# A change to a kernel

A Trainium2 kernel in Tile. Each change is traced through the code before it is run; then its result is given, and at the end why.

## The inputs

From the reference program:

~~~python
D_MODEL = 1024
BATCH = 1
SEQ = 256
DEPTH = 2
D_MIX = D_MODEL
DIFF_HEADS = 4
DIFF_HD = 32
DIL_HEADS = 4
DIL_HD = 64
DIL_PATTERNS = ((128, 1), (512, 4), (2048, 16))
MLA_HEADS = 4
MLA_Q_LORA = 384
MLA_KV_LORA = 128
MLA_NOPE = 64
MLA_ROPE = 32
MLA_V = 64
ROPE_THETA = 10000.0
SWA_HEADS = 4
SWA_KV_HEADS = 2
SWA_HD = 64
SWA_WINDOW = 128
Q_BLOCK = 128
BAND_BLOCK = 128
D_FF = 2816
N_EXPERTS = 8
TOP_K = 2
D_FF_EXPERT = 3584
MOE_BLOCK = 256
RMS_EPS = 1e-6
NEG_INF = -1e30
N_ALIBI = DIFF_HEADS + DIL_HEADS + SWA_HEADS
IN_WIDTHS = (
    DIFF_HEADS * 2 * DIFF_HD, DIFF_HEADS * 2 * DIFF_HD, DIFF_HEADS * 2 * DIFF_HD,
    DIL_HEADS * DIL_HD, DIL_HEADS * DIL_HD, DIL_HEADS * DIL_HD,
    MLA_Q_LORA, MLA_KV_LORA, MLA_ROPE,
    SWA_HEADS * SWA_HD, SWA_KV_HEADS * SWA_HD, SWA_KV_HEADS * SWA_HD,
)
IN_COLS = 2592
kernel_name = 'hybrid_parallel_heads_diff_dilated_mla_swa_moe'
_drawn_inputs = setup_inputs
def setup_inputs(seed: int = 0) -> dict:
    key = jax.random.key(seed)
    ks = jax.random.split(key, 24)
    n_dense = (DEPTH + 1) // 2
    n_moe = DEPTH // 2
    nrm = lambda k, shape, sc: jax.random.normal(k, shape, jnp.float32) * sc
    gain = lambda k, shape: 1.0 + 0.02 * jax.random.normal(k, shape, jnp.float32)
    return {
        'x': nrm(ks[0], (BATCH, SEQ, D_MODEL), 1.0),
        'attn_norm': gain(ks[1], (DEPTH, D_MODEL)),
        'w_in': nrm(ks[2], (DEPTH, D_MODEL, IN_COLS), D_MODEL ** -0.5),
        'w_out': nrm(ks[3], (DEPTH, D_MIX, D_MODEL), D_MIX ** -0.5),
        'diff_lambda': nrm(ks[4], (DEPTH, 4, DIFF_HD), 0.1),
        'diff_subln': gain(ks[5], (DEPTH, 2 * DIFF_HD)),
        'mla_q_norm': gain(ks[6], (DEPTH, MLA_Q_LORA)),
        'mla_w_uq': nrm(ks[7], (DEPTH, MLA_Q_LORA, MLA_HEADS * (MLA_NOPE + MLA_ROPE)), MLA_Q_LORA ** -0.5),
        'mla_kv_norm': gain(ks[8], (DEPTH, MLA_KV_LORA)),
        'mla_w_ukv': nrm(ks[9], (DEPTH, MLA_KV_LORA, MLA_HEADS * (MLA_NOPE + MLA_V)), MLA_KV_LORA ** -0.5),
        'swa_sinks': nrm(ks[10], (DEPTH, SWA_HEADS), 0.5),
        'ffn_norm': gain(ks[11], (DEPTH, D_MODEL)),
        'ffn_w1': nrm(ks[12], (n_dense, D_MODEL, D_FF), D_MODEL ** -0.5),
        'ffn_w3': nrm(ks[13], (n_dense, D_MODEL, D_FF), D_MODEL ** -0.5),
        'ffn_w2': nrm(ks[14], (n_dense, D_FF, D_MODEL), D_FF ** -0.5),
        'moe_router': nrm(ks[15], (n_moe, D_MODEL, N_EXPERTS), D_MODEL ** -0.5),
        'moe_w1': nrm(ks[16], (n_moe, N_EXPERTS, D_MODEL, D_FF_EXPERT), D_MODEL ** -0.5),
        'moe_w3': nrm(ks[17], (n_moe, N_EXPERTS, D_MODEL, D_FF_EXPERT), D_MODEL ** -0.5),
        'moe_w2': nrm(ks[18], (n_moe, N_EXPERTS, D_FF_EXPERT, D_MODEL), D_FF_EXPERT ** -0.5),
        'final_norm': gain(ks[19], (D_MODEL,)),
    }
def setup_inputs(seed=0):
    import zlib
    import numpy as np
    out = dict(_drawn_inputs(seed))
    spreads = {}
    factors = {'mla_q_norm': 8.0, 'mla_kv_norm': 2.954, 'final_norm': 2.841}
    for name, (base, spread) in spreads.items():
        noise = np.random.default_rng([zlib.crc32(name.encode()), seed]).standard_normal(out[name].shape)
        drawn = base * np.exp(spread * noise) if base else spread * noise
        out[name] = jnp.asarray(drawn.astype(out[name].dtype))
    for name, factor in factors.items():
        out[name] = (out[name] * factor).astype(out[name].dtype)
    return out
~~~

## The kernel

This version passes the check below. Parts that the changes do not touch are left out, as marked.

~~~python
import math
from contextlib import ExitStack
import numpy as np
import concourse.bass as bass
import concourse.tile as tile
from concourse import mybir
from concourse._compat import with_exitstack
import concourse._compat as _compat
def _quiet(msg, *args, **kwargs):
    pass
_compat.warn_once_per_call_stack = _quiet
_compat.log.warn_once_per_call_stack = _quiet
# ... lines 13 to 24 left out
S = 256
D = 1024
KC = 8
DFF = 2816
NF0 = DFF // 128
E = 8
FE = 3584
NJ = FE // 512
EPS = 1e-6
NEG = -1e30
UNIT = 2048
PIECE = 1024
CFG = (6, 6, 5)
# ... lines 38 to 43 stand in the diff
    k = w.shape[0] // 128
    return w.reshape(k, 128, w.shape[1])[:, :, cols].transpose(1, 0, 2)
SEQ = ("cq", "dq", "dk", "lat", "va", "up", "*0", "vb", "lq", "lk", "*1", "*2", "sq", "sk", "*3")
def _t1_units():
    kinds = {"cq": [[1024]] * 4, "va": [[832, 832]] * 2, "vb": [[1024, 1024]], "up": [[768, 896]],
             "sk": [[1024]]}
    units = []
    for l in range(2):
        for k in SEQ:
            if k[0] != "*" and k != "lat":
                units += kinds.get(k, [[1024, 1024]])
# ... lines 55 to 58 left out
def _pack_t1(w_in, w_out, w_uq, w_ukv, w1, w3, w2):
    sizes = [n for u in _t1_units() for n in u]
    units = [sum(u) for u in _t1_units()]
# ... lines 62 to 64 left out
    for i, u in enumerate(_t1_units()):
        o = 0
        for n in u:
            where.append((i, o, n))
            o += n
    done = [0]
    def put(p):
        i, o, n = where[done[0]]
        assert p.size == 128 * n, (p.shape, n)
        out[starts[i]:starts[i + 1]].reshape(128, units[i])[:, o:o + n] = p.reshape(128, n)
        done[0] += 1
    r = np.arange
    for l in range(2):
        w = w_in[l]
        wo = w_out[l].reshape(8, 128, D).transpose(1, 0, 2)
        for k in SEQ:
            if k == "cq":
# ... lines 82 to 106 left out
        groups = [int(k[1]) for k in SEQ if k[0] == "*"]
# ... lines 108 to 140 left out
def _consts():
# ... lines 142 to 144 left out
    causal = np.where(dist >= 0, 0.0, NEG)
# ... lines 146 to 149 left out
    bias = [np.where(dist >= 0, -s * dist, NEG) for s in sa]
# ... lines 151 to 156 left out
    rope = np.concatenate([cos, cos, -sin, sin], axis=2).reshape(128, 128)
    att = np.concatenate([causal] + bias + [rope], axis=1).astype(np.float32)
# ... lines 159 to 165 left out
class Stream:
# ... lines 167 to 173 left out
        self.slots = list(slots)
        self.n_raw = self.n_split = self.n_get = 0
        self.raw, self.hl = {}, {}
# ... lines 177 to 182 left out
    def widen(self, slots):
        self.slots += slots
        self.load_to(len(self.units) - 1)
# ... lines 186 to 193 left out
    def split_to(self, p):
        nc = self.nc
        while self.n_split <= min(p, len(self.pieces) - 1):
            i, o, n = self.pieces[self.n_split]
            self.load_to(i)
            raw = self.raw[i][0][:, o:o + n]
            h = self.h_pool.tile([128, PIECE], F32R, name="wh")
            l = self.l_pool.tile([128, PIECE], F32R, name="wl")
            nc.scalar.activation(h[:, :n], raw, AF.Copy)
            nc.vector.tensor_sub(l[:, :n], raw, h[:, :n].bitcast(F32))
            self.hl[self.n_split] = (h[:, :n], l[:, :n])
            self.n_split += 1
            if o + n == sum(self.units[i][1]):
                self.slots.append(self.raw.pop(i)[1])
                self.load_to(len(self.units) - 1)
    def get(self):
        p = self.n_get
        self.n_get += 1
        self.split_to(p + self.ahead)
        due = [fn for n, fn in self.later if n <= self.n_get]
        self.later = [v for v in self.later if v[0] > self.n_get]
        for fn in due:
            fn()
        return self.hl.pop(p)
@with_exitstack
def trunk(ctx, tc, a, out, stop=None):
    nc = tc.nc
    pe, dve, act, pool = nc.tensor, nc.vector, nc.scalar, nc.gpsimd
    RAW, NHL, AHEAD = CFG
    rawp = ctx.enter_context(tc.tile_pool(name="rawp", bufs=RAW, reuse_waits="tile"))
    hp = ctx.enter_context(tc.tile_pool(name="hp", bufs=NHL, reuse_waits="tile"))
    lp = ctx.enter_context(tc.tile_pool(name="lp", bufs=NHL, reuse_waits="tile"))
    com = ctx.enter_context(tc.tile_pool(name="com", bufs=1, reuse_waits="tile"))
    big = ctx.enter_context(tc.tile_pool(name="big", bufs=1, side="right", reuse_waits="tile"))
    tr = ctx.enter_context(ExitStack())
    trp = tr.enter_context(tc.tile_pool(name="trunk", bufs=1, side="right", reuse_waits="tile"))
    def raw_slot():
        return rawp.tile([128, UNIT], F32, name="raw")
    def big_slot(tag):
        return lambda: big.tile([128, UNIT], F32, name="raw", tag=tag)
# ... lines 234 to 254 left out
    st = Stream(nc, (hp, lp), units, AHEAD, [raw_slot] * RAW)
# ... lines 256 to 263 left out
    ident, iota = cst[:, 0:128], cst[:, 128:256]
# ... lines 265 to 274 left out
    sink_v = par[:, 384:392].rearrange("p (l h) -> p l h", l=2)
    lam = trp.tile([128, 8], F32, name="lam")
    lam_s = trp.tile([128, 2, 2, 32], F32, name="lam_s")
    neg_lam = trp.tile([128, 2], F32, name="neg_lam")
    neg_sink = trp.tile([128, 2, 4], F32, name="neg_sink")
# ... lines 280 to 283 left out
    def small_setup():
        pool.dma_start(par, bcast(P_LAM, P_FIN - P_LAM))
        for l in range(2):
            for m in range(2):
                dve.tensor_mul(lam_s[:, l, m, :], lam_v[:, l, 2 * m, :], lam_v[:, l, 2 * m + 1, :])
            dve.tensor_scalar(subln[:, l, :], sub_v[:, l, :], 1.0 - lam_init[l], None, op0=ALU.mult)
        dve.tensor_reduce(lam[:, 0:4].rearrange("p (l m) -> p l m", l=2), lam_s, AX, ALU.add)
        act.activation(lam[:, 4:8], lam[:, 0:4], AF.Exp)
        for l in range(2):
            dve.tensor_sub(neg_lam[:, l:l + 1], lam[:, 5 + 2 * l:6 + 2 * l], lam[:, 4 + 2 * l:5 + 2 * l])
            dve.tensor_scalar(neg_lam[:, l:l + 1], neg_lam[:, l:l + 1], -lam_init[l], None, op0=ALU.add)
        dve.tensor_scalar(neg_sink, sink_v, -1.0, None, op0=ALU.mult)
    def rsqrt(ss, n, cols):
        m = com.tile([128, 8], F32, name="rs_m", bufs=4)
        r = com.tile([128, 8], F32, name="rs_r", bufs=4)
        ns = n if isinstance(n, list) else [n]
        w = cols // len(ns)
        for i, v in enumerate(ns):
            dve.tensor_scalar(m[:, w * i:w * i + w], ss[:, w * i:w * i + w], 1.0 / v, EPS, op0=ALU.mult, op1=ALU.add)
        pool.tensor_tensor(r[:, :cols], m[:, :cols], half[:, :cols], op=ALU.pow)
        return r
    def mm3(o, lh, ll, rh, rl, start, stop, **kw):
        pe.matmul(o, lh, rh, start=start, stop=False, **kw)
        pe.matmul(o, lh, rl, start=False, stop=False, **kw)
        pe.matmul(o, ll, rh, start=False, stop=stop, **kw)
    def split_evac(h, l, src):
        act.activation(h, src, AF.Copy)
        dve.tensor_sub(l, src, h.bitcast(F32))
    def tok(v, t):
        return v[:, 128 * t:128 * t + 128]
    xh = big.tile([128, KC, S], F32R, name="xh", tag="xh")
    xl = big.tile([128, KC, S], F32R, name="xl", tag="xl")
    Rrow = trp.tile([128, S], F32, name="Rrow")
    ssum = trp.tile([128, S], F32, name="ssum")
    def enter(g, b, delta=None):
        c2 = slice(2 * b, 2 * b + 2)
        if delta is not None:
            dve.tensor_add(xT[:, c2], delta, xT[:, c2])
        for i in (2 * b, 2 * b + 1) if g is not None else ():
            act.activation(xh[:, i], xT[:, i], AF.Copy, scale=gains[:, g, i:i + 1])
            dve.scalar_tensor_tensor(xl[:, i], xT[:, i], gains[:, g, i:i + 1], xh[:, i].bitcast(F32),
                                     op0=ALU.mult, op1=ALU.subtract)
        if g is None:
            return
        sq = trp.tile([128, 2, S], F32, name="sqx", bufs=1)
        act.activation(sq, xT[:, c2], AF.Square)
        if b == 0:
            pool.tensor_add(ssum, sq[:, 0], sq[:, 1])
# ... lines 332 to 347 stand in the diff
        for c in chunks:
            for i, (h, lo) in enumerate(zip(rh, rl)):
                o = acc[c // 2][:, 256 * (c % 2):256 * (c % 2) + 256]
                wsl = (slice(None), i, slice(128 * (c - chunks[0]), 128 * (c - chunks[0]) + 128))
                s0 = first and i == 0 and c % 2 == 0
                s1 = last and i == len(rh) - 1 and c % 2 == 1
                pe.matmul(o, wh[wsl], h, start=s0, stop=False, skip_group_check=True)
                pe.matmul(o, wh[wsl], lo, start=False, stop=False, skip_group_check=True)
                pe.matmul(o, wl[wsl], h, start=False, stop=s1, skip_group_check=True)
    psx = ctx.enter_context(ExitStack())
    ps = psx.enter_context(tc.tile_pool(name="ps", bufs=1, space=PSUM, reuse_waits="tile"))
    bankA, bankB, bankC = banks(ps, "A", 4), banks(ps, "B", 3), banks(ps, "C", 1)
    groups = [int(k[1]) for k in SEQ if k[0] == "*"]
    def layer(l):
        at = ExitStack()
        ap = at.enter_context(tc.tile_pool(name=f"att{l}", bufs=1, side="right", reuse_waits="tile"))
        acc, b3, pob = bankA, bankB, bankC
        ac = ap.tile([128, N_ATT], F32, name="ac")
# ... lines 366 to 375 stand in the diff
                for t in range(2):
                    for k in range(nk):
# ... lines 378 to 411 stand in the diff
                r = rsqrt(ss, [384, 128], 2)
                dve.tensor_scalar(r[:, 0:2], r[:, 0:2], rs[:, t:t + 1], None, op0=ALU.mult)
# ... lines 414 to 490 stand in the diff
                dve.tensor_tensor_reduce(s[:, sl], bank[:, sl], bias(i), -1.0, init(i), ALU.add, ALU.min,
                                         nm[:, i:i + 1])
            for i in range(2):
                sl = slice(i * w, i * w + w)
                act.activation(e[:, sl], s[:, sl], AF.Exp, bias=nm[:, i:i + 1], scale=-1.0,
                               accum_out=den[:, i:i + 1])
            return e[:, :2 * w].rearrange("p (i k) -> p i k", i=2), nm
        def transposed(ev, kb):
            n = 2 * kb
            p = b3()
            for i in range(n):
                pe.transpose(p[:, 128 * i:128 * i + 128],
                             ev[:, i // kb, 128 * (i % kb):128 * (i % kb) + 128], ident)
# ... lines 504 to 515 stand in the diff
            for c in range(2):
# ... lines 517 to 583 stand in the diff
            pe.matmul(o, tok(v["lq"][r0:r0 + 64, h // 2], t), v["lk"][r0:r0 + 64, h // 2, :w], start=True, stop=True)
        def s_mla(o, h, t, w):
            pe.matmul(o, tok(v["mqT"][:, h], t), v["mkT"][:, h, :w], start=True, stop=True)
# ... lines 587 to 626 stand in the diff
            mm = bankB
            rt = fp.tile([128, KC, E], F32, name="rt")
            tri = fp.tile([128, 128], F32, name="tri")
            pool.dma_start(rt, a["router"])
            pool.dma_start(tri, a["cst"][:, 320:448])
            dve.tensor_mul(rg, rt, gains[:, 3, :, None].to_broadcast([128, KC, E]))
            dve.tensor_copy(trib, tri)
            py = [bankA() for b in range(4)]
            hid = {}
            def g1(f):
                p = mm()
                for i in range(2):
                    h, lo = st.get()
                    hv, lv = (w.rearrange("p (k n) -> p k n", n=128) for w in (h, lo))
                    o = p[:, 256 * i:256 * i + 256]
                    for k in range(KC):
                        pe.matmul(o, hv[:, k], xh[:, k], start=k == 0, stop=False)
# ... lines 644 to 650 stand in the diff
                tl = fp.tile([128, S], F32R, name="tl", bufs=4)
                dve.tensor_mul(gu, p.rearrange("p (i t) -> p i t", i=2), Rrow[:, None, :].to_broadcast([128, 2, S]))
                act.activation(sg, gu[:, 0], AF.Silu)
                dve.tensor_mul(sg, gu[:, 1], sg)
                act.activation(th, sg, AF.Copy)
                dve.tensor_sub(tl, sg, th.bitcast(F32))
                hid[f] = (th, tl)
            def g2(f):
                h, lo = st.get()
                th, tl = hid.pop(f)
                accumulate(py, h[:, None, :], lo[:, None, :], [th], [tl], [f], range(KC), f == 0, f == NF0 - 1)
# ... lines 662 to 668 left out
            for b in range(4):
                enter(1, b, py[b].rearrange("p (c t) -> p c t", c=2))
    def moe():
        tr.close()
        mp = ctx.enter_context(tc.tile_pool(name="moe", bufs=1, reuse_waits="tile"))
        nat = [[bankA() for q in range(2)] for t in range(2)]
        xnh = [mp.tile([128, D], F32R, name=f"xnh{t}") for t in range(2)]
        xnl = [mp.tile([128, D], F32R, name=f"xnl{t}") for t in range(2)]
        lT = mp.tile([E, S], F32, name="lT", tag="hd")
        pl = bankB()
        def natural(q):
            for k in range(4 * q, 4 * q + 4):
                for t in range(2):
                    pe.transpose(nat[t][q][:, 128 * (k % 4):128 * (k % 4) + 128], tok(xT[:, k], t), ident)
            for t in range(2):
                act.activation(xnh[t][:, 512 * q:512 * q + 512], nat[t][q], AF.Copy)
        def rest(q):
            sl = slice(512 * q, 512 * q + 512)
# ... lines 687 to 690 left out
        for k in range(KC):
# ... lines 692 to 713 left out
        bank = bankB()
# ... lines 715 to 738 left out
        rs = rsqrt(ss, D, 2)
# ... lines 740 to 748 left out
        def gates():
            for t in range(2):
                dve.tensor_scalar(lg[:, t], lg[:, t], rs[:, t:t + 1], None, op0=ALU.mult)
            gm = mp.tile([128, 2, 2], F32, name="gmx")
# ... lines 753 to 760 left out
        ps = ctx.enter_context(tc.tile_pool(name="psm", bufs=1, space=PSUM, reuse_waits="tile"))
        acc = banks(ps, "acc", 4)
        mm = banks(ps, "mm", 2)
# ... lines 764 to 833 left out
        def experts(half, st):
            G, Y, YS, HT, TT = {}, {}, {}, {}, {}
            st.ahead = MAHEAD
            def products(e, p, extra):
                for s in range(4):
                    h, lo = st.get()
                    hv, lv = (v.rearrange("p (k n) -> p k n", n=512) for v in (h, lo))
# ... lines 841 to 871 left out
            def g2(e, j, extra):
                if j == 0:
                    Y[e] = [mm(), mm()]
                for i in range(4):
                    h, lo = st.get()
# ... lines 877 to 913 left out
            for i, (e, j) in enumerate(steps):
# ... lines 915 to 922 left out
                if e + 1 < E and j == 2:
                    st.defer(1, later(prepare, e + 1))
                if e + 1 < E and j == 3:
                    for q in range(2):
                        ks = list(range(4 * q, 4 * q + 4))
                        b[2 * q] = [later(lambda ks: (G[e + 1].gather(ks, tp),
                                                      st.defer(1, later(G[e + 1].gathered, ks))), ks)]
                if e + 1 < E and j == 4:
                    b[0] = [lambda: (G[e + 1].back(), st.defer(1, G[e + 1].backed))]
                if i == len(steps) - 1:
                    st.ahead = TAHEAD
# ... lines 934 to 938 left out
            yh = mp.tile([128, D], F32R, name="yh")
            yl = mp.tile([128, D], F32R, name="yl")
            YS[E - 1] = yh, yl
            def half_in(c):
                st.split_to(len(st.pieces) - 1)
                sl = slice(512 * c, 512 * c + 512)
                split_evac(yh[:, sl], yl[:, sl], Y[E - 1][c])
                fin.gains(c)
            def half_out(c):
                scatter(E - 1, c, [0, 1], 0)
                st.flush()
# ... lines 950 to 952 left out
            half_out(1)
        experts(0, st)
        cnt = nc.values_load(cmaxi[0:1, 0:1], min_val=0, max_val=S)
        with tc.If(cnt > 128):
            dve.tensor_scalar(pos, pos, -128.0, None, op0=ALU.add)
            st2 = Stream(nc, (hp, lp), units[n_t1:], AHEAD, [raw_slot] * RAW)
            st2.load_to(RAW - 1)
# ... lines 960 to 968 stand in the diff
    pool.dma_start(gfin, a["par"][P_FIN:P_FIN + D].rearrange("(c n) -> c n", n=128))
    rg = com.tile([128, KC, E], F32, name="rg")
    trib = com.tile([128, 128], BF, name="trib")
    onesb = com.tile([128, 128], BF, name="onesb")
    pool.memset(onesb, 1.0)
# ... lines 974 to 980 stand in the diff
        moe()
_NAMES = ['x', 'attn_norm', 'w_in', 'w_out', 'diff_lambda', 'diff_subln', 'mla_q_norm', 'mla_w_uq', 'mla_kv_norm',
          'mla_w_ukv', 'swa_sinks', 'ffn_norm', 'ffn_w1', 'ffn_w3', 'ffn_w2', 'moe_router', 'moe_w1', 'moe_w3',
          'moe_w2', 'final_norm']
def host_arrays(v):
    par = np.empty(N_PAR, np.float32)
    for l in range(2):
# ... lines 988 to 992 left out
    par[P_FIN:P_FIN + D] = v['final_norm']
    gains = np.concatenate([v['attn_norm'], v['ffn_norm']], axis=0)
    att, cst = _consts()
    return {
        "xT": np.ascontiguousarray(v['x'].reshape(S, KC, 128).transpose(2, 1, 0)),
        "gains": np.ascontiguousarray(gains.reshape(4, KC, 128).transpose(2, 0, 1)),
        "wt1": _pack_t1(v['w_in'], v['w_out'], v['mla_w_uq'], v['mla_w_ukv'], v['ffn_w1'], v['ffn_w3'], v['ffn_w2']),
        "wmoe": _pack_moe(v['moe_w1'][0], v['moe_w3'][0], v['moe_w2'][0]),
        "router": np.ascontiguousarray(v['moe_router'][0].reshape(KC, 128, E).transpose(1, 0, 2)),
        "par": par,
        "att": att,
        "cst": cst,
    }
def kernel(**inputs):
# ... lines 1007 to 1012 left out
    out = nc.dram_tensor("out", (S, D), F32, kind="ExternalOutput").ap()
# ... lines 1014 to 1016 left out
    return r.results[0]["out"].reshape(1, S, D)
~~~

## The check

Each version is built for the chip and then run in the instruction-level simulator with its race detector on. The run must end, and the outputs must be finite and agree with the reference within bounds. A version can fail by a data race, a semaphore race, a deadlock, NaN or inf, wrong values, a read of memory that it has not written, or a refusal by the build. The simulator fills memory that was never written with NaN and refuses most reads of bytes that still belong to an earlier tile. Tile gives a tile its slot at its first write; tiles of one tag take their slots in the order in which the code first writes them, while other ready work may be reordered; a deadlock over slots is found when the kernel is built. The race detector takes semaphore waits and drains, with what follows from them, as order. Queue order serves between TensorE's matmuls and transposes, except in the row-tile case below; on another engine it does not order a compute instruction's write after an earlier compute instruction's read, whatever the distance. It also counts as data races, when nothing orders them, two engines on one PSUM bank and 32-partition quadrant, reads included; two matmuls from different row tiles of one tiling mode into one bank and quadrant; and two Pool instructions in which different Q7 cores both read or both write the same 16 partitions, the cores being counted from each operand's start partition. A wait on an engine's compute instruction covers its earlier compute instructions. Most reads of SBUF or PSUM bytes last written under another tensor's name are refused, padding included.

## Change 1, to the kernel above

~~~diff
--- before.py
+++ after.py
@@ -38,6 +38,7 @@
 MAHEAD = 5
 TAHEAD = 2
 SMALL = 2
+DRAIN = 3
 C_QA, C_KA, C_VA, C_QB, C_KB, C_VB, C_CQ, C_CKV, C_KPE, C_QD, C_KD, C_VD = (
     0, 256, 512, 768, 1024, 1280, 1536, 1920, 2048, 2080, 2336, 2464)
 def _chunks(w, cols):
@@ -332,16 +333,16 @@
         else:
             pool.tensor_add(ssum, ssum, sq[:, 0])
             pool.tensor_add(ssum, ssum, sq[:, 1])
-    def rstd(bank):
+    def rstd_col(bank):
         p = bank()
         for t in range(2):
             pe.matmul(p[:, t:t + 1], tok(ssum, t), ones, start=True, stop=True)
-        rs = rsqrt(p[:, 0:2], D, 2)
+        return rsqrt(p[:, 0:2], D, 2)
+    def rstd_row(bank, rs):
         p = bank()
         for t in range(2):
             pe.transpose(p[:, 128 * t:128 * t + 128], rs[:, t:t + 1].to_broadcast([128, 128]), ident)
         act.activation(Rrow, p[:, :S], AF.Copy)
-        return rs
     def banks(pl, tag, bufs):
         return lambda: pl.tile([128, 512], F32, name=tag, bufs=bufs)
     def accumulate(acc, wh, wl, rh, rl, kcs, chunks, first, last):
@@ -366,10 +367,16 @@
         causal = ac[:, 0:256]
         table = ac[:, 256:3328].rearrange("p (h k) -> p h k", h=12)
         rope = ac[:, 3328:3456].rearrange("p (t k) -> p t k", t=2)
-        gm = ap.tile([128, 512], F32, name="gm")
-        def proj_nat(nk, n):
-            outs = [acc()[:, :n] for t in range(2)]
-            for i in range(KC // nk):
+        gm = ap.tile([128, 512], F32, name="gm", tag="pT", bufs=2)
+        v = {}
+        parts = []
+        def add(us, fn, ready=None, fresh=False):
+            parts.append((us, fn, ready, fresh))
+        def proj_nat(nk, n, done):
+            outs = []
+            def piece(i):
+                if i == 0:
+                    outs.extend(acc()[:, :n] for t in range(2))
                 h, lo = st.get()
                 hv = h.rearrange("p (k n) -> p k n", n=n)
                 lv = lo.rearrange("p (k n) -> p k n", n=n)
@@ -378,34 +385,39 @@
                         kk = nk * i + k
                         mm3(outs[t], tok(xh[:, kk], t), tok(xl[:, kk], t), hv[:, k], lv[:, k],
                             kk == 0, kk == KC - 1)
-            return outs
-        def proj_T(n_tiles, scale, name):
-            p = acc()
-            for i in range(n_tiles):
+            for i in range(KC // nk):
+                add(nk * n / 400, lambda i=i: piece(i))
+            add(0, lambda: done(outs))
+        def proj_T(name, scale=1.0, n_tiles=2, ready=None):
+            box = []
+            def piece(i):
+                if i == 0:
+                    box.append(acc())
                 h, lo = st.get()
-                hv, lv = (v.rearrange("p (k n) -> p k n", n=128) for v in (h, lo))
-                o = p[:, 256 * i:256 * i + 256]
+                hv, lv = (w.rearrange("p (k n) -> p k n", n=128) for w in (h, lo))
+                o = box[0][:, 256 * i:256 * i + 256]
                 for k in range(KC):
                     pe.matmul(o, hv[:, k], xh[:, k], start=k == 0, stop=False)
                     pe.matmul(o, hv[:, k], xl[:, k], start=False, stop=False)
                     pe.matmul(o, lv[:, k], xh[:, k], start=False, stop=k == KC - 1)
-            d = ap.tile([128, 2, 256], F32, name=name, tag="qk", bufs=4)
-            dve.scalar_tensor_tensor(d[:, :n_tiles], p[:, :256 * n_tiles].rearrange("p (i t) -> p i t", t=256), scale,
-                                     Rrow[:, None, :].to_broadcast([128, n_tiles, S]), op0=ALU.mult, op1=ALU.mult)
-            return d
-        v = {}
-        rs = None
-        def p_cq():
-            nonlocal rs
-            v["c"] = []
-            ps2 = proj_nat(2, 512)
-            rs = rstd(b3)
+            def done():
+                d = ap.tile([128, 2, 256], F32, name=name, tag="qk", bufs=4)
+                dve.scalar_tensor_tensor(d[:, :n_tiles],
+                                         box[0][:, :256 * n_tiles].rearrange("p (i t) -> p i t", t=256), scale,
+                                         Rrow[:, None, :].to_broadcast([128, n_tiles, S]), op0=ALU.mult, op1=ALU.mult)
+                v[name] = d
+            for i in range(n_tiles):
+                add(2.6, lambda i=i: piece(i), ready)
+            add(0, done)
+        def set_rs():
+            v["rs"] = rstd_col(b3)
             nc.sync.dma_start(gm, bcast(P_QKV + 512 * l, 512))
             nc.sync.dma_start(ac, a["att"])
-            if l == 0:
-                small_setup()
-            for t, p in enumerate(ps2):
-                c = ap.tile([128, 512], F32, name="cqn", tag="e", bufs=3)
+        def done_c(outs):
+            rs = v["rs"]
+            v["c"] = []
+            for t, p in enumerate(outs):
+                c = ap.tile([128, 512], F32, name="cqn", tag="e", bufs=4)
                 ss = ap.tile([128, 2], F32, name="mss", bufs=2)
                 act.activation(c[:, :384], p[:, :384], AF.Square, scale=rs[:, t:t + 1], accum_out=ss[:, 0:1])
                 act.activation(c[:, 384:], p[:, 384:], AF.Square, scale=rs[:, t:t + 1], accum_out=ss[:, 1:2])
@@ -414,77 +426,126 @@
                 dve.scalar_tensor_tensor(c[:, :384], p[:, :384], r[:, 0:1], gm[:, :384], op0=ALU.mult, op1=ALU.mult)
                 dve.scalar_tensor_tensor(c[:, 384:], p[:, 384:], r[:, 1:2], gm[:, 384:], op0=ALU.mult, op1=ALU.mult)
                 v["c"].append(c)
-        def p_va():
+        def done_va(outs):
             v["kpe"], v["va"], v["vd"] = [], [], []
-            for t, p in enumerate(proj_nat(2, 416)):
+            for t, p in enumerate(outs):
                 kv = ap.tile([128, 416], F32, name="va", bufs=2)
-                act.activation(kv, p, AF.Copy, scale=rs[:, t:t + 1])
+                act.activation(kv, p, AF.Copy, scale=v["rs"][:, t:t + 1])
                 v["kpe"].append(kv[:, 0:32])
                 v["va"].append(kv[:, 32:288])
                 v["vd"].append(kv[:, 288:416])
-        def p_vb():
+        def done_vb(outs):
             v["vb"] = []
-            for t, p in enumerate(proj_nat(4, 256)):
+            for t, p in enumerate(outs):
                 vb = ap.tile([128, 256], F32, name="vb", bufs=2)
-                act.activation(vb, p, AF.Copy, scale=rs[:, t:t + 1])
+                act.activation(vb, p, AF.Copy, scale=v["rs"][:, t:t + 1])
                 v["vb"].append(vb)
-        def p_lat():
-            v["cT"] = []
-            for t in range(2):
-                p = b3()
-                for c in range(4):
-                    pe.transpose(p[:, 128 * c:128 * c + 128], v["c"][t][:, 128 * c:128 * c + 128], ident)
-                ch = ap.tile([128, 4, 128], F32R, name="cTh", tag="pT", bufs=2)
-                cl = ap.tile([128, 4, 128], F32R, name="cTl", tag="s", bufs=2)
-                split_evac(ch, cl, p.rearrange("p (c t) -> p c t", c=4))
-                v["cT"].append((ch, cl))
+        def lat(t):
+            p = b3()
+            for c in range(4):
+                pe.transpose(p[:, 128 * c:128 * c + 128], v["c"][t][:, 128 * c:128 * c + 128], ident)
+            ch = ap.tile([128, 4, 128], F32R, name="cTh", tag="pT", bufs=2)
+            cl = ap.tile([128, 4, 128], F32R, name="cTl", tag="s", bufs=2)
+            split_evac(ch, cl, p.rearrange("p (c t) -> p c t", c=4))
+            v["cT", t] = ch, cl
         def bc(x, n=4):
             return x[:, None, :].to_broadcast([128, n, x.shape[-1]])
-        def p_up():
+        def up(t):
+            if t == 0:
+                v["upw"] = st.get(), st.get()
+                v["vm"], v["mqk"] = [], []
+            (h, lo), (h2, lo2) = v["upw"]
+            ch, cl = v["cT", t]
+            pq, pk = acc(), acc()
+            for c in range(3):
+                wh, wl = (h, lo) if c < 2 else (h2, lo2)
+                o = 384 * (c % 2)
+                mm3(pq[:, :384], ch[:, c], cl[:, c], wh[:, o:o + 384], wl[:, o:o + 384], c == 0, c == 2)
+            mm3(pk, ch[:, 3], cl[:, 3], h2[:, 384:896], lo2[:, 384:896], True, True)
+            q_ = ap.tile([128, 4, 96], F32, name="mq", bufs=2)
+            k_ = ap.tile([128, 4, 96], F32, name="mk", bufs=1)
+            v_ = ap.tile([128, 4, 64], F32, name="vm", bufs=2)
+            t1 = ap.tile([128, 4, 32], F32, name="ropet", bufs=2)
+            qv = pq[:, :384].rearrange("p (h d) -> p h d", h=4)
+            kv = pk.rearrange("p (h d) -> p h d", h=4)
+            rt = rope[:, t]
+            t2 = ap.tile([128, 64], F32, name="ropek", bufs=2)
+            kpe = v["kpe"][t]
+            dve.tensor_mul(t2[:, 0:32], kpe, rt[:, 0:32])
+            dve.tensor_mul(t2[:, 32:48], kpe[:, 16:32], rt[:, 32:48])
+            dve.tensor_mul(t2[:, 48:64], kpe[:, 0:16], rt[:, 48:64])
+            dve.tensor_add(k_[:, :, 64:96], bc(t2[:, 0:32]), bc(t2[:, 32:64]))
+            dve.tensor_mul(t1, qv[:, :, 64:96], bc(rt[:, 0:32]))
+            dve.tensor_mul(q_[:, :, 64:80], qv[:, :, 80:96], bc(rt[:, 32:48]))
+            dve.tensor_mul(q_[:, :, 80:96], qv[:, :, 64:80], bc(rt[:, 48:64]))
+            dve.tensor_add(q_[:, :, 64:96], q_[:, :, 64:96], t1)
+            act.activation(k_[:, :, 0:64], kv[:, :, 0:64], AF.Copy)
+            act.activation(v_, kv[:, :, 64:128], AF.Copy)
+            act.activation(q_[:, :, 0:64], qv[:, :, 0:64], AF.Copy)
+            v["vm"].append(v_.rearrange("p h d -> p (h d)"))
+            v["mqk"].append((q_, k_))
+        def up_T(t):
+            if t == 0:
+                mqk = big.tile([96, 2, 4, S], F32, name="mqk", tag="mqk")
+                v["mqT"], v["mkT"] = mqk[:, 0], mqk[:, 1]
+            q_, k_ = v["mqk"][t]
+            for src, dst, sc in ((k_, v["mkT"], 1.0), (q_, v["mqT"], 96 ** -0.5)):
+                p = b3()
+                for hh in range(4):
+                    pe.transpose(p[:96, 128 * hh:128 * hh + 128], src[:, hh, :], ident)
+                act.activation(dst[:, :, 128 * t:128 * t + 128], p[:96].rearrange("p (h t) -> p h t", h=4),
+                               AF.Copy, scale=sc)
+        oT_h = big.tile([128, KC, S], F32R, name="oTh", tag="oTh")
+        oT_l = big.tile([128, KC, S], F32R, name="oTl", tag="oTl")
+        po = []
+        started, finished = [], []
+        def w_out(i, k):
+            if not po:
+                po.extend(acc() for b in range(4))
             h, lo = st.get()
-            h2, lo2 = st.get()
-            v["vm"] = []
-            mqk = big.tile([96, 2, 4, S], F32, name="mqk", tag="mqk")
-            mqT, mkT = mqk[:, 0], mqk[:, 1]
-            for t in range(2):
-                ch, cl = v["cT"][t]
-                pq, pk = acc(), acc()
-                for c in range(3):
-                    wh, wl = (h, lo) if c < 2 else (h2, lo2)
-                    o = 384 * (c % 2)
-                    mm3(pq[:, :384], ch[:, c], cl[:, c], wh[:, o:o + 384], wl[:, o:o + 384], c == 0, c == 2)
-                mm3(pk, ch[:, 3], cl[:, 3], h2[:, 384:896], lo2[:, 384:896], True, True)
-                q_ = ap.tile([128, 4, 96], F32, name="mq", bufs=2)
-                k_ = ap.tile([128, 4, 96], F32, name="mk", bufs=1)
-                v_ = ap.tile([128, 4, 64], F32, name="vm", bufs=2)
-                t1 = ap.tile([128, 4, 32], F32, name="ropet", bufs=2)
-                qv = pq[:, :384].rearrange("p (h d) -> p h d", h=4)
-                kv = pk.rearrange("p (h d) -> p h d", h=4)
-                rt = rope[:, t]
-                act.activation(q_[:, :, 0:64], qv[:, :, 0:64], AF.Copy)
-                act.activation(k_[:, :, 0:64], kv[:, :, 0:64], AF.Copy)
-                act.activation(v_, kv[:, :, 64:128], AF.Copy)
-                dve.tensor_mul(t1, qv[:, :, 64:96], bc(rt[:, 0:32]))
-                dve.tensor_mul(q_[:, :, 64:80], qv[:, :, 80:96], bc(rt[:, 32:48]))
-                dve.tensor_mul(q_[:, :, 80:96], qv[:, :, 64:80], bc(rt[:, 48:64]))
-                dve.tensor_add(q_[:, :, 64:96], q_[:, :, 64:96], t1)
-                t2 = ap.tile([128, 64], F32, name="ropek", bufs=2)
-                kpe = v["kpe"][t]
-                dve.tensor_mul(t2[:, 0:32], kpe, rt[:, 0:32])
-                dve.tensor_mul(t2[:, 32:48], kpe[:, 16:32], rt[:, 32:48])
-                dve.tensor_mul(t2[:, 48:64], kpe[:, 0:16], rt[:, 48:64])
-                dve.tensor_add(k_[:, :, 64:96], bc(t2[:, 0:32]), bc(t2[:, 32:64]))
-                v["vm"].append(v_.rearrange("p h d -> p (h d)"))
-                for src, dst, sc in ((q_, mqT, 96 ** -0.5), (k_, mkT, 1.0)):
-                    p = b3()
-                    for hh in range(4):
-                        pe.transpose(p[:96, 128 * hh:128 * hh + 128], src[:, hh, :], ident)
-                    act.activation(dst[:, :, 128 * t:128 * t + 128], p[:96].rearrange("p (h t) -> p h t", h=4),
-                                   AF.Copy, scale=sc)
-            v["mqT"], v["mkT"] = mqT, mkT
+            accumulate(po, h[:, None, :], lo[:, None, :], [oT_h[:, k]], [oT_l[:, k]], [k], range(KC),
+                       i == 0 and k == 2 * groups[0], False)
+        proj_nat(2, 512, lambda outs: (set_rs(), done_c(outs)))
+        if l == 0:
+            add(0, small_setup)
+        proj_T("dq", 32 ** -0.5)
+        parts.insert(len(parts) - 2, (0, lambda: rstd_row(b3, v["rs"]), None, False))
+        proj_T("dk")
+        add(.4, lambda: lat(0))
+        add(.4, lambda: lat(1))
+        proj_nat(2, 416, done_va)
+        n_first = len(parts)
+        add(2.1, lambda: up(0))
+        add(.9, lambda: up_T(0), fresh=True)
+        add(2.1, lambda: up(1))
+        proj_nat(4, 256, done_vb)
+        add(.9, lambda: up_T(1), fresh=True)
+        proj_T("lq", 0.125)
+        proj_T("lk")
+        n_1 = len(parts)
+        proj_T("sq", 0.125, ready=lambda: len(started) >= 4)
+        proj_T("sk", n_tiles=1, ready=lambda: len(started) >= 4)
+        n_3 = len(parts)
+        for i, g in enumerate(groups[:3]):
+            for k in (2 * g, 2 * g + 1):
+                add(2.6, lambda i=i, k=k: w_out(i, k), ready=lambda g=g: finished.count(g) == 2)
+        n_parts = len(parts)
+        def fill(us):
+            n = 0
+            while parts and (us > 0 or parts[0][0] == 0):
+                cost, fn, ready, fresh = parts[0]
+                if (ready and not ready()) or (fresh and n):
+                    break
+                parts.pop(0)
+                fn()
+                us -= cost
+                n += 1
+        def need(n):
+            while len(parts) > n_parts - n:
+                parts.pop(0)[1]()
         def soft(bank, w, bias, den, init):
             s = ap.tile([128, 512], F32, name="s", tag="s", bufs=2)
-            e = ap.tile([128, 512], F32, name="e", tag="e", bufs=3)
+            e = ap.tile([128, 512], F32, name="e", tag="e", bufs=4)
             nm = ap.tile([128, 2], F32, name="nm", bufs=4)
             for i in range(2):
                 sl = slice(i * w, i * w + w)
@@ -504,12 +565,10 @@
             d = ap.tile([128, 512], F32, name="pT", tag="pT", bufs=2)
             act.activation(d[:, :128 * n], p[:, :128 * n], AF.Copy)
             return d[:, :128 * n].rearrange("p (i b q) -> p i b q", i=2, b=kb)
-        oT_h = big.tile([128, KC, S], F32R, name="oTh", tag="oTh")
-        oT_l = big.tile([128, KC, S], F32R, name="oTl", tag="oTl")
-        def values(po, pT, hh, t, vals, vsl):
+        def values(out, pT, hh, t, vals, vsl):
             for i, h in enumerate(hh):
                 for kb in range(t + 1):
-                    pe.matmul(po[:, 64 * h:64 * h + 64], pT[:, i, kb, :], vals[kb][:, vsl(h)],
+                    pe.matmul(out[:, 64 * h:64 * h + 64], pT[:, i, kb, :], vals[kb][:, vsl(h)],
                               start=kb == 0, stop=kb == t)
         def finish(g, t, on):
             p = b3()
@@ -517,67 +576,88 @@
                 pe.transpose(p[:, 128 * c:128 * c + 128], on[:, 128 * c:128 * c + 128], ident)
             sl = (slice(None), slice(2 * g, 2 * g + 2), slice(128 * t, 128 * t + 128))
             split_evac(oT_h[sl], oT_l[sl], p[:, :256].rearrange("p (c t) -> p c t", c=2))
+            finished.append(g)
         def h4(x):
             return x.rearrange("p (h d) -> p h d", h=4)
+        def head(h):
+            return slice(64 * h, 64 * h + 64)
         odd_even = (slice(0, 4, 2), slice(1, 4, 2))
         in_order = (slice(0, 2), slice(2, 4))
-        def attend(g, t, score, vals, vsl, heads, bias, sinks=False):
+        held = {}
+        def attend(g, t, b, score, vals, vsl, heads, bias, sinks=False):
             w = 128 * (t + 1)
-            po = pob()
-            den = ap.tile([128, 4], F32, name="den", bufs=3)
-            for b, hs in enumerate(heads):
-                hh = range(4)[hs]
+            hs = heads[b]
+            hh = range(4)[hs]
+            bank = b3()
+            for i, h in enumerate(hh):
+                score(bank[:, i * w:(i + 1) * w], h, t, w)
+            d = ap.tile([128, 4], F32, name="dn", bufs=4)
+            ev, nm = soft(bank, w, lambda i: bias(hh[i])[:, 256 - w:], d,
+                          lambda i: neg_sink[:, l, hh[i]:hh[i] + 1] if sinks else 3e38)
+            if sinks:
+                dve.tensor_tensor(d[:, 2:4], sink_v[:, l, hs], nm, op=ALU.add)
+                act.activation(d[:, 2:4], d[:, 2:4], AF.Exp)
+            started.append(g)
+            yield
+            pT = transposed(ev, t + 1)
+            if b == 0:
+                den = ap.tile([128, 4], F32, name="den", bufs=3)
+                held[g, t] = den, pob()
+            den, out = held[g, t]
+            if sinks:
+                dve.tensor_add(d[:, 0:2], d[:, 0:2], d[:, 2:4])
+            dve.reciprocal(den[:, hs], d[:, 0:2])
+            yield
+            values(out, pT, hh, t, vals(), vsl)
+            if b == 0:
+                return
+            on = ap.tile([128, 256], F32, name="on", bufs=2)
+            dve.tensor_mul(h4(on), h4(out[:, :256]), den[:, :, None].to_broadcast([128, 4, 64]))
+            yield
+            finish(g, t, on)
+        def diff(t, b):
+            qa, ka = v["dq"], v["dk"]
+            w = 128 * (t + 1)
+            hh = range(4)[odd_even[b]]
+            pr = []
+            for m in range(2):
                 bank = b3()
                 for i, h in enumerate(hh):
-                    score(bank[:, i * w:(i + 1) * w], h, t, w)
-                d = ap.tile([128, 4], F32, name="dn", bufs=3)
-                ev, nm = soft(bank, w, lambda i: bias(hh[i])[:, 256 - w:], d,
-                              lambda i: neg_sink[:, l, hh[i]:hh[i] + 1] if sinks else 3e38)
-                if sinks:
-                    dve.tensor_tensor(d[:, 2:4], sink_v[:, l, hs], nm, op=ALU.add)
-                    act.activation(d[:, 2:4], d[:, 2:4], AF.Exp)
-                    dve.tensor_add(d[:, 0:2], d[:, 0:2], d[:, 2:4])
-                dve.reciprocal(den[:, hs], d[:, 0:2])
-                pT = transposed(ev, t + 1)
-                values(po, pT, hh, t, vals, vsl)
+                    r0 = 64 * (h % 2) + 32 * m
+                    pe.matmul(bank[:, i * w:(i + 1) * w], tok(qa[r0:r0 + 32, h // 2], t),
+                              ka[r0:r0 + 32, h // 2, :w], start=True, stop=True, tile_position=(r0, 0))
+                d = ap.tile([128, 4], F32, name="dn", bufs=4)
+                ev, _ = soft(bank, w, lambda i: table[:, hh[i], 256 - w:], d, lambda i: 3e38)
+                pr.append((ev, d))
+            started.append(0)
+            yield
+            (e1, d1), (e2, d2) = pr
+            dve.reciprocal(d1[:, 0:2], d1[:, 0:2])
+            dve.reciprocal(d2[:, 0:2], d2[:, 0:2])
+            dve.tensor_scalar(d2[:, 0:2], d2[:, 0:2], neg_lam[:, l:l + 1], None, op0=ALU.mult)
+            for i in range(2):
+                dve.tensor_scalar(e2[:, i], e2[:, i], d2[:, i:i + 1], None, op0=ALU.mult)
+                dve.scalar_tensor_tensor(e1[:, i], e1[:, i], d1[:, i:i + 1], e2[:, i], op0=ALU.mult, op1=ALU.add)
+            yield
+            pT = transposed(e1, t + 1)
+            if b == 0:
+                held[0, t] = pob()
+            out = held[0, t]
+            yield
+            values(out, pT, hh, t, v["va"], head)
+            if b == 0:
+                return
             on = ap.tile([128, 256], F32, name="on", bufs=2)
-            dve.tensor_mul(h4(on), h4(po[:, :256]), den[:, :, None].to_broadcast([128, 4, 64]))
-            finish(g, t, on)
-        def head(h):
-            return slice(64 * h, 64 * h + 64)
-        def diff(t):
-            qa, ka = v["dq"], v["dk"]
-            w = 128 * (t + 1)
-            po = pob()
-            for hs in odd_even:
-                hh = range(4)[hs]
-                pr = []
-                for m in range(2):
-                    bank = b3()
-                    for i, h in enumerate(hh):
-                        r0 = 64 * (h % 2) + 32 * m
-                        pe.matmul(bank[:, i * w:(i + 1) * w], tok(qa[r0:r0 + 32, h // 2], t),
-                                  ka[r0:r0 + 32, h // 2, :w], start=True, stop=True, tile_position=(r0, 0))
-                    d = ap.tile([128, 4], F32, name="dn", bufs=3)
-                    ev, _ = soft(bank, w, lambda i: table[:, hh[i], 256 - w:], d, lambda i: 3e38)
-                    pr.append((ev, d))
-                (e1, d1), (e2, d2) = pr
-                dve.reciprocal(d1[:, 0:2], d1[:, 0:2])
-                dve.reciprocal(d2[:, 0:2], d2[:, 0:2])
-                dve.tensor_scalar(d2[:, 0:2], d2[:, 0:2], neg_lam[:, l:l + 1], None, op0=ALU.mult)
-                for i in range(2):
-                    dve.tensor_scalar(e2[:, i], e2[:, i], d2[:, i:i + 1], None, op0=ALU.mult)
-                    dve.scalar_tensor_tensor(e1[:, i], e1[:, i], d1[:, i:i + 1], e2[:, i], op0=ALU.mult, op1=ALU.add)
-                pT = transposed(e1, t + 1)
-                values(po, pT, hh, t, v["va"], head)
-            on = ap.tile([128, 256], F32, name="on", bufs=2)
-            sq = ap.tile([128, 256], F32, name="sq", tag="s", bufs=2)
+            sq = ap.tile([128, 256], F32, name="sqd")
             ss = ap.tile([128, 4], F32, name="dss", bufs=2)
-            act.activation(sq, po[:, :256], AF.Square)
+            act.activation(on, out[:, :256], AF.Copy)
+            act.activation(sq, on, AF.Square)
+            yield
             dve.tensor_reduce(ss, h4(sq), AX, ALU.add)
             r = rsqrt(ss, 64, 4)
-            dve.tensor_mul(h4(on), h4(po[:, :256]), r[:, 0:4, None].to_broadcast([128, 4, 64]))
             dve.tensor_mul(h4(on), h4(on), subln[:, l, None, :].to_broadcast([128, 4, 64]))
+            dve.tensor_mul(h4(on), h4(on), r[:, 0:4, None].to_broadcast([128, 4, 64]))
+            yield
             finish(0, t, on)
         def s_dil(o, h, t, w):
             r0 = 64 * (h % 2)
@@ -587,40 +667,47 @@
         def s_swa(o, h, t, w):
             r0 = 64 * (h // 2)
             pe.matmul(o, tok(v["sq"][r0:r0 + 64, h % 2], t), v["sk"][r0:r0 + 64, 0, :w], start=True, stop=True)
-        def att(g, t):
+        def unit(g, t, b):
             if g == 0:
-                diff(t)
-            elif g == 1:
-                attend(1, t, s_dil, v["vb"], head, odd_even, lambda h: table[:, 4 + h])
-            elif g == 2:
-                attend(2, t, s_mla, v["vm"], head, in_order, lambda h: causal)
-            else:
-                attend(3, t, s_swa, v["vd"], lambda h: head(h // 2), in_order, lambda h: table[:, 8 + h], sinks=True)
-        todo = {"cq": p_cq, "va": p_va, "vb": p_vb, "lat": p_lat, "up": p_up}
-        scale = {"dq": 32 ** -0.5, "lq": 0.125, "sq": 0.125}
-        for k in SEQ:
-            if k[0] == "*":
-                if l == 1 and k == SEQ[-1]:
-                    st.widen([big_slot("mqk"), big_slot("xh"), big_slot("xl")])
-                for t in range(2):
-                    att(int(k[1]), t)
-            elif k in todo:
-                todo[k]()
-            else:
-                v[k] = proj_T(1 if k == "sk" else 2, scale.get(k, 1.0), k)
-        po = [acc() for b in range(4)]
-        for i, g in enumerate(groups[:3]):
-            for k in (2 * g, 2 * g + 1):
-                h, lo = st.get()
-                accumulate(po, h[:, None, :], lo[:, None, :], [oT_h[:, k]], [oT_l[:, k]], [k], range(KC),
-                           i == 0 and k == 2 * g, False)
+                return diff(t, b)
+            if g == 1:
+                return attend(1, t, b, s_dil, lambda: v["vb"], head, odd_even, lambda h: table[:, 4 + h])
+            if g == 2:
+                return attend(2, t, b, s_mla, lambda: v["vm"], head, in_order, lambda h: causal)
+            return attend(3, t, b, s_swa, lambda: v["vd"], lambda h: head(h // 2), in_order,
+                          lambda h: table[:, 8 + h], sinks=True)
+        need(n_first)
+        need_of = {0: n_first, 1: n_1, 2: n_1, 3: n_3}
+        alive = []
+        def turn(us):
+            for i, u in enumerate(list(alive)):
+                if next(u, "end") == "end":
+                    alive.remove(u)
+                if i == 0:
+                    fill(us / 2)
+            fill(us / 2)
+        slots = [(g, t, b) for g in groups for t in range(2) for b in range(2)]
+        for n, (g, t, b) in enumerate(slots):
+            need(need_of[g])
+            if l == 1 and (g, t, b) == (groups[3], 0, 0):
+                st.widen([big_slot("mqk"), big_slot("xh"), big_slot("xl")])
+            us = sum(p[0] for p in parts) / (len(slots) - n + DRAIN)
+            alive.append(unit(g, t, b))
+            next(alive[-1])
+            fill(us * .5)
+            old = alive.pop()
+            turn(us * .5)
+            alive.append(old)
+        while alive:
+            turn(sum(p[0] for p in parts) / 2)
+        need(n_parts)
         g = groups[3]
         for c in range(2):
             h, lo = (w.rearrange("p (k n) -> p k n", n=512) for w in st.get())
             accumulate(po, h, lo, [oT_h[:, 2 * g], oT_h[:, 2 * g + 1]], [oT_l[:, 2 * g], oT_l[:, 2 * g + 1]],
                        [2 * g, 2 * g + 1], range(4 * c, 4 * c + 4), False, True)
-        for b in range(4):
-            enter(2 if l == 0 else None, b, po[b].rearrange("p (c t) -> p c t", c=2))
+            for b in (2 * c, 2 * c + 1):
+                enter(2 if l == 0 else None, b, po[b].rearrange("p (c t) -> p c t", c=2))
         at.close()
     def ffn0():
         with tc.tile_pool(name="ffn", bufs=1, side="right", reuse_waits="tile") as fp:
@@ -644,7 +731,7 @@
                         pe.matmul(o, hv[:, k], xl[:, k], start=False, stop=False)
                         pe.matmul(o, lv[:, k], xh[:, k], start=False, stop=k == KC - 1)
                 if f == 0:
-                    rstd(mm)
+                    rstd_row(mm, rstd_col(mm))
                 gu = fp.tile([128, 2, S], F32, name="gu", bufs=2)
                 sg = fp.tile([128, S], F32, name="sg", bufs=2)
                 th = fp.tile([128, S], F32R, name="th", bufs=4)
@@ -960,9 +1047,11 @@
             experts(1, st2)
     def dump():
         nc.sync.dma_start(a["dump"], xT)
-    for b in range(4):
-        enter(0, b)
-    layer(0)
+    with tc.manual_schedule():
+        for b in range(4):
+            enter(0, b)
+            st.split_to(b)
+        layer(0)
     if stop == "l0":
         return dump()
     gfin = com.tile([8, 128], F32, name="gfin")
@@ -974,7 +1063,8 @@
     ffn0()
     if stop == "f0":
         return dump()
-    layer(1)
+    with tc.manual_schedule():
+        layer(1)
     if stop == "l1":
         return dump()
     with tc.manual_schedule():
~~~

### Trace

1. Hunks in order.
- `DRAIN = 3` only enters the divisor of `us`.
- `rstd` becomes `rstd_col` and `rstd_row`, each taking one bank.
- `gm` moves to tag `pT` (bufs 2). Projections become closures in `parts`.
- `done_c`, `done_va` and `done_vb` are evacuations. `e` goes from 3 to 4 slots.
- `p_lat` and `p_up` become `lat(t)`, `up(t)` and `up_T(t)`. `cTh` stays in `pT`, `cTl` stays in `s`, and `mk` has 1 slot.
- `w_out` takes 4 `acc` banks. The order of `parts`, `fill` and `need` is new.
- `attend` and `diff` become generators; `dn` has 4 slots, `sqd` is new, and `held` keeps `pob()`.
- `turn` and `slots` interleave units and parts. `enter` is split by `c`.
- `ffn0` calls `rstd_row(mm, rstd_col(mm))`.
- `enter(0, b)`, `st.split_to(b)` and both layers run under `tc.manual_schedule()`.

2. `rstd_col`/`rstd_row`. The column is written by `set_rs` in the first `done`. `parts.insert(len(parts) - 2, ...)` comes after `proj_T("dq")`, which has added piece 0, piece 1 and done. The row part therefore sits between piece 0 and piece 1, before `done` reads `Rrow`. `v["rs"]` exists by then. Closed.

3. Small setup. `neg_lam` and `subln` are written in `small_setup`, which is part of `n_first`, so they precede `diff`. `rope` and `table` come from the `ac` DMA in `set_rs`. Closed by `need(n_first)`.

4. Consumption order of the stream. The `SEQ` packing is cq, dq, dk, va, up, vb, lq, lk, sq, sk, then w_out. The parts call `get` in that same order. up has two pieces of 768 and 896 columns, and `v["upw"] = st.get(), st.get()` takes both. Closed.

5. Order of parts and units. `n_first` is taken after `proj_nat(2, 416, done_va)` and before `up(0)`. The groups are [0, 1, 2, 3], so slot 0 is `diff(0, 0)`. The remaining costs are about 2.1 + .9 + 2.1 + 5.12 + .9 + 5.2 + 5.2 + 5.2 + 2.6 + 15.6 = 44.9. Divided by 16 + 3 that gives `us` about 2.4.
- `next(alive[-1])` issues two scores and two `soft` calls.
- `fill(1.2)` runs `up(0)` (cost 2.1) and stops.
- The unit is popped, so `turn(1.2)` only does `fill(.6)`, which runs `up_T(0)`. It is `fresh`, but n is 0.
- Slot 1 starts its unit, and then `fill` runs `up(1)`.
The order is therefore up(0), up_T(0), up(1). Even a different `us` keeps it, since `parts` is popped from the front.

6. Tag `s`. `lat(0)` and `lat(1)` fill both slots with `cTl`, and their readers are the matmuls of `up(0)` and `up(1)`. `diff(0, 0)` writes `s` from VectorE before either has been issued. Can this be satisfied? The first `s` needs `cTl` 0 released by `up(0)`. On TensorE only two score matmuls stand in front of `up(0)`, its weights are already split, and its `acc` banks are those of dq and dk, already evacuated. If each engine keeps its own order, that wait can be met. The second `s` could take the first one's slot after its `Exp`, if slots come from a free pool; with strict rotation it would need `up(1)`. Left as dependent on the slot rule. If the manual schedule is one global order, even the first `s` cannot be placed.

7. Pools `hp`/`lp` at `up`. `CFG = (6, 6, 5)` gives NHL 6 and AHEAD 5. Let up's pieces be q and q+1.
- The first `get` calls `self.split_to(p + self.ahead)` with p = q, so pieces q to q+5 exist: six tiles in six slots.
- The second `get` calls `split_to(q+6)`, a seventh `h`. Every held piece is still unread: q and q+1 are for `up`, q+2 and later for vb and lq. The earliest to be released is q or q+1.
- Who reads q last? `(h, lo), (h2, lo2) = v["upw"]` is used by `up(0)` and again by `up(1)`. The release of q needs `up(1)`'s matmuls.
The constructor lines that store the ahead value are left out, but `AHEAD` is passed to `Stream` and `get` reads `self.ahead`.

8. Does the old code meet the same demand? Yes, both gets preceded the loop over t. But the layer was not under `manual_schedule`, so ready work on ScalarE, the evacuations of `q_` and `k_`, could move ahead of the blocked split, and `up` for t = 1 could proceed. The change removes that freedom.

9. With code order kept on each engine, the cycle is traced:
- ScalarE: `nc.scalar.activation(h[:, :n], raw, AF.Copy)` for q+6 waits for the release of q or q+1, which is a TensorE matmul in `up(1)`.
- ScalarE, later in the same queue: `act.activation(k_[:, :, 0:64], kv[:, :, 0:64], AF.Copy)` from `up(0)`. The Trainium skill's PSUM page states that ScalarE's queue is strict FIFO, so this copy cannot pass.
- TensorE: `pe.transpose(p[:96, ...], src[:, hh, :], ident)` in `up_T(0)` reads all 96 columns of `k_`, so it waits for that copy.
- TensorE, later: the matmuls of `up(1)`, which would release q. The same skill page states that MATMULs start and complete in program order; a transpose is a matmul with the mode on.
Each of the four waits for the next. Can any slot free otherwise? Pieces q+2 to q+5 are read only by later parts behind `up(1)`. Can `up_T(0)` be behind `up(1)`? Only if `parts` were reordered, and `fill` and `need` both pop index 0. The cycle stands. The `lp` write on VectorE has the same wait.

10. Remaining places, briefly.
- `e`: at slot 2, e1 of unit 0 and both of unit 1 are held, and two more are wanted. That makes five live tiles in four slots until unit 0's transposes, issued later in `turn`, read e1. Those are on TensorE and depend on earlier VectorE work, so per-engine order can serve it.
- `pT`: `up(1)` is issued in slot 1's first fill, before unit 0's third step, so `cTh` is read by then. Closed.
- `pob` has one bank. The values of (0, 0, 0) and (0, 0, 1) share it through `held`, and the next unit pair takes it later. VectorE/ScalarE evacuate it in the final value step.
- `on` in `diff`: the norm now multiplies by `subln` and then by `r`. The product is the same up to rounding.
- `w_out` waits for `finished.count(g) == 2`, so `oT_h` is written before its read.
- `enter` for banks 2c and 2c+1 comes after `accumulate` has closed chunks 4c to 4c+3. Closed.

11. Weighing. Step 9 gives a wait cycle over weight slots that holds for any filler budget, provided `manual_schedule` keeps code order per engine. Step 6 adds a second slot wait on later-coded work, which fails under a stricter order. Races and values have no comparable finding. The forecast is that slot allocation finds no way forward in layer 0 at `up(0)`, or already at the first `s`. The reservation is whether the manual schedule lets ScalarE's ready work overtake.

Verdict before the run: it deadlocks (chance of passing: 27 in 100).

### Result

The version deadlocked.

~~~text
DeadlockException: Deadlock detected!
Tile wh_542 (needed by I-544, InstActivation from kernel.py::203) is waiting for a slot of tag 'wh' (without tag= or offset=, a tile's tag is its name) of pool 'hp' (bufs=6); all of that tag's slots are held by wh_392, wh_442, wh_460, wh_476, wh_494, wh_536.
Tile raw_654 (needed by I-655, InstDMACopy from kernel.py::192) is waiting for a slot of tag 'raw' (without tag= or offset=, a tile's tag is its name) of pool 'rawp' (bufs=6); all of that tag's slots are held by raw_219, raw_301, raw_366, raw_446, raw_480, raw_540.
If the tiles on a line above must be live at the same time, raise bufs= for their tag or give some of them another tag.
  line 1104, in kernel: with tile.TileContext(nc) as tc:
~~~

## Trying a fix

Steps 7 and 9 found it: `wh_542` is the seventh piece split, by the second `get` of `up(0)`; `wh_392` and `wh_442` are up's own weights, and `wh_460` to `wh_536` are later pieces. `raw_654` follows. That `get` must split no further.

~~~diff
--- before.py
+++ after.py
@@ -453,5 +453,8 @@
         def up(t):
             if t == 0:
-                v["upw"] = st.get(), st.get()
+                w0 = st.get()
+                st.ahead -= 1
+                v["upw"] = w0, st.get()
+                st.ahead += 1
                 v["vm"], v["mqk"] = [], []
             (h, lo), (h2, lo2) = v["upw"]
~~~

With `ahead` at 4, the second `get` asks for nothing beyond the six pieces already split. The next `get`, for vb, splits two more, after `up(1)` has been issued and releases two slots. The chief risk is the `e` tag: in slot 2 ScalarE waits for transposes coded later. The TensorE work before them seems independent of that wait, with three `b3` banks just enough. Space and races stay unproven. Chance of passing: 72 in 100.

The patched version passed the check.

The run confirms that holding the second `get` to the six split pieces cures the fault for the check, and that step 10's `e` tiles find their slots; the patched version was not run on a chip. No order is added. Piece 18 is split one `get` later, with less look-ahead there. A seventh slot in `hp` and `lp` is another place to mend, if the space allows.

## Why change 1 failed

Six slots and code order kept on each engine decide the case: a split may not wait for a release by TensorE work that itself needs later ScalarE work. The count comes from `CFG`, the order from `tc.manual_schedule()`, which the failure bears out. Before the change both `get` calls also preceded the loop over t, but the layer was scheduled freely, so ready ScalarE work could overtake the blocked split.

On a chip. The build stops while the instructions are being ordered, so no program exists and nothing reaches a chip.

The trace in hindsight. The forecast was right. Steps 7 and 9 decided it. A slip in step 6: "only two score matmuls stand in front of `up(0)`". `diff` loops two `m` over two heads, so there are four, and step 5's "two scores" has the same miscount; neither changes the loop. Step 9's "Each of the four waits for the next" has the direction wrong: each item waits for the one listed before it, and the first, the split, waits for the last; the cycle is the same. The first message names `wh` and `raw` but no `s`, and I-544 stands behind the `Exp` calls of `diff(0, 0)` on ScalarE, which settles step 6's doubt about `s`; the deadlock itself settles step 11's reservation about overtaking. Step 10's five `e` tiles in four slots are settled too: the patched version keeps that unit loop and passed. Step 7 leaned on left-out constructor lines for the ahead value, which the names confirm.

To carry over. When a change puts code under `tc.manual_schedule()` and other work stands between two readers of held weight pieces, whether the change put it there or, as here, it stood there before, count the slots that the prefetch wants while they are held. Then check that the last reader does not sit behind anything that the blocked split's engine must do later.
